# One transformer layer: convolution, GLA and MoBA mixing, FFN, gated embedding

A Trainium2 kernel in raw Bass, and a series of changes to it. Each change is traced through the code, then its result is given.

The sync engine streams weight chunks through `raw`, a ring of four slots. The scalar engine copies each chunk to `w_hi`, the vector engine puts the remainder in `w_lo`, and the tensor engine adds three products per tile (high by high, high by low, low by high) into `acc[0]` (PSUM banks 0 and 1) or `acc[1]` (banks 6 and 7). The counting semaphores `chunk_landed`, `chunk_high`, `chunk_split` and `chunk_used` carry each chunk from load to reuse of its slot, and `taken` hands an accumulator back once its sums have been read. Banks 2 to 5 (`fa`, `fb`) hold transposes and smaller products, and the feed-forward part uses all eight banks as `wide`. The last four groups gate the embedding product with a `Tanh`, add it to `xtok` and store the result from `fin`.

## The inputs

The reference program's inputs, by name, type and shape:

~~~text
x: float32 [1, 256, 2048]
p: float32 [1, 1, 256, 256]
norm_mix_g: float32 [1, 2048]
w_in: float32 [1, 2048, 5648]
conv_w: float32 [1, 31, 512]
conv_b: float32 [1, 512]
conv_ln_g: float32 [1, 512]
conv_ln_b: float32 [1, 512]
w_conv_out: float32 [1, 512, 2048]
gla_w_a2: float32 [1, 16, 256]
gla_b_a: float32 [1, 256]
gla_norm_g: float32 [1, 128]
w_gla_out: float32 [1, 512, 2048]
moba_q_norm_g: float32 [1, 128]
moba_k_norm_g: float32 [1, 128]
w_moba_out: float32 [1, 1024, 2048]
w_gate: float32 [1, 2048, 6144]
b_gate: float32 [1, 6144]
w_out: float32 [1, 2048, 2048]
norm_ffn_g: float32 [1, 2048]
w_up: float32 [1, 2048, 11264]
ffn_conv_w: float32 [1, 3, 11264]
w_down: float32 [1, 5632, 2048]
norm_ple_g: float32 [1, 2048]
w_ple_gate: float32 [1, 2048, 2048]
w_ple: float32 [1, 256, 2048]
~~~

## The kernel

This version passes the check below. Parts that the changes do not touch are left out, as marked.

~~~python
import numpy as np
import concourse.bass as bass
from concourse import mybir
F32 = mybir.dt.float32
F32R = mybir.dt.float32r
ALU = mybir.AluOpType
ACT = mybir.ActivationFunctionType
AX_X = mybir.AxisListType.X
P = 128
D = 2048
S = 256
TT = S // P
KD = D // P
EPS = 1e-6
CONV_CH = D // 4
TAPS = 31
GLA_HEADS, GLA_DK, GLA_DV, GLA_RANK, GLA_TAU, GLA_CHUNK = 4, 64, 128, 16, 16.0, 64
HEADS, HD = 8, 128
PLE = 256
FFN = 5632
FT = FFN // P
FFN_TAPS = 3
RING = 4
W = 512
CH = 1024
QD = 4
C_VAL, C_GATE, C_QK, C_GV, C_GR, C_GA, C_MQ, C_MK, C_MV = 0, 512, 1024, 1536, 2048, 2560, 2576, 3600, 4624
GROUPS = []
# ... lines 29 to 42 left out
DOWN1 = UP1 + 16 * PAIRS1
UP2 = DOWN1 + 4 * K1 // 2
DOWN2 = UP2 + 16 * PAIRS2
PLEG = DOWN2 + 4 * K2 // 2
END = PLEG + 32
GROUP_AT = {}
for _n, (_name, _g, _c0, _k) in enumerate(GROUPS):
    for _j in range(_k):
        GROUP_AT[_c0 + _j] = (_name, _g, _j, _k, _n)
FIRST = {(name, g): c0 for name, g, c0, _ in GROUPS}
LAST = {(name, g): c0 + k - 1 for name, g, c0, k in GROUPS}
NUMBER = {(name, g): n for n, (name, g, _, _) in enumerate(GROUPS)}
N_STRAIGHT = len(GROUPS)
PAR = 10
GLU = 19
DECAY = 28
SILU_R = LAST["gr", 0] + 5
CONV_LN = 57
GLA = 70
MOBA = FIRST["yB", 0]
U_H = 0
U_A = U_H + 8
U_B = U_A + 1
U_C = U_B + 1
U_P = U_C + HEADS
U_M = U_P + 1
U_X1 = U_M + 4
U_F = U_X1 + 4
U_X2 = U_F + PAIRS1 + PAIRS2
R_MIX, R_CB, R_LG, R_LB, R_GLA, R_Q, R_K, R_FFN, R_PLE, R_ALL = 0, 16, 20, 24, 28, 29, 30, 31, 47, 63
START = 8
STAT_CONV = 8
MASKED = -1e30
def trunk(nc, x, p, norm_mix_g, w_in, conv_w, conv_b, conv_ln_g, conv_ln_b, w_conv_out,
# ... lines 77 to 79 left out
    KB = 1024
    base = (nc.sbuf_base + KB - 1) // KB * KB
    top = [base]
    def at(name, shape, dtype, offset):
        return nc.alloc_sbuf_tensor_at(name, shape, dtype, offset=offset)
    def new(name, shape, dtype=F32):
        n = 4 * int(np.prod(shape[1:]))
        t = at(name, shape, dtype, top[0])
        top[0] += (n + 63) // 64 * 64
        return t
# ... lines 90 to 112 left out
    def ar(name, shape, kb, dtype=F32):
        return at(name, shape, dtype, arena + int(kb * KB))
# ... lines 115 to 163 left out
    fin = ar("fin", [P, 2, TT, W], 36.5)
    psum = nc.alloc_psum_tensor("psum", [P, 8, 512], F32)
    acc = [psum[:, b:b + 2, :].rearrange("p b (j s) -> p (b j) s", j=2) for b in (0, 6)]
    fa = psum[:, 2:4, :]
    fb = psum[:, 4:6, :]
    wide = [psum[:, QD * i:QD * i + QD, :] for i in range(2)]
    def flat(t):
        return t[:].rearrange("p a b -> p (a b)")
    def sem(name):
        return nc.alloc_semaphore(name)
    chunk_landed = [sem(f"chunk_landed{i}") for i in range(RING)]
    chunk_high, chunk_split, chunk_used = sem("chunk_high"), sem("chunk_split"), sem("chunk_used")
    taken = [sem("taken0"), sem("taken1")]
    unit_full, unit_high, unit_split = sem("unit_full"), sem("unit_high"), sem("unit_split")
    x_landed = [sem(f"x_landed{q}") for q in range(4)]
    x_first, first_high, first_split = sem("x_first"), sem("first_high"), sem("first_split")
    gain_landed, par_landed, p_landed = sem("gain_landed"), sem("par_landed"), sem("p_landed")
    out_landed = [sem("out_landed0"), sem("out_landed1")]
    consts = sem("consts")
    ms_ready, rs_ready = sem("ms_ready"), sem("rs_ready")
    gain_turned, gain_ready, par_turned, par_ready = (
        sem(n) for n in ("gain_turned", "gain_ready", "par_turned", "par_ready"))
    ssq_ready = sem("ssq_ready")
    xq_turned = sem("xq_turned")
    rx_ready = sem("rx_ready")
    glu_ready, glu_turned, glu_taken = sem("glu_ready"), sem("glu_turned"), sem("glu_taken")
    gqk_turned, gqk_ready = sem("gqk_turned"), sem("gqk_ready")
    gr_ready, gr_turned, gr_taken = sem("gr_ready"), sem("gr_turned"), sem("gr_taken")
    rs_spread, rb_ready = sem("rs_spread"), sem("rb_ready")
    act_step, dve_step, pool_step = sem("act_step"), sem("dve_step"), sem("pool_step")
    la_sums, la_abs, la_exp, la_ready = sem("la_sums"), sem("la_abs"), sem("la_exp"), sem("la_ready")
    bc_sums, bc_ready = sem("bc_sums"), sem("bc_ready")
    conv_ready, mean_sums, xc_ready, xcsq_ready, var_sums, yh_ready, ytanh_ready = (
        sem(n) for n in ("conv_ready", "mean_sums", "xc_ready", "xcsq_ready", "var_sums", "yh_ready", "ytanh_ready"))
    xcsq_folded = sem("xcsq_folded")
    norm_sums, k_scaled, qk_turned, qk_taken = (sem(n) for n in ("norm_sums", "k_scaled", "qk_turned", "qk_taken"))
    exps_wanted, exps_ready, level_ready, level_sums, att_ready = (
        sem(n) for n in ("exps_wanted", "exps_ready", "level_ready", "level_sums", "att_ready"))
    gla_o, gla_osq, gla_oss, gla_r = sem("gla_o"), sem("gla_osq"), sem("gla_oss"), sem("gla_r")
    sc_sums, sc_ready, sc_exp, pr_ready, pr_turned, pT_ready, pv_sums = (
        sem(n) for n in ("sc_sums", "sc_ready", "sc_exp", "pr_ready", "pr_turned", "pT_ready", "pv_sums"))
    gate_ready, gate_merged = sem("gate_ready"), sem("gate_merged")
    bias_landed = [sem("bias_landed0"), sem("bias_landed1")]
    m_turned = sem("m_turned")
    p_turned = sem("p_turned")
    x_turned = sem("x_turned")
    tap_ready, cg_ready, tg_ready = sem("tap_ready"), sem("cg_ready"), sem("tg_ready")
    r2_ready, pg_ready, out_ready = sem("r2_ready"), sem("pg_ready"), sem("out_ready")
    tile0_sums, tile_gate = sem("tile0_sums"), sem("tile_gate")
    cv_ready = sem("cv_ready")
    rB_taken, low_sums, up_scaled = sem("rB_taken"), sem("low_sums"), sem("up_scaled")
    def filled(u):
        return u + 1 - U_A
    def unit_dst(u):
        if u == U_A:
            return a_hi[:], a_lo[:], 4
        if u == U_B:
            return o_hi[:], o_lo[:], 4
        if u < U_P:
            return c_hi[:, u - U_C:u - U_C + 1, :], c_lo[:, u - U_C:u - U_C + 1, :], 1
        if u == U_P:
            return p_hi[:], p_lo[:], 2
        if u < U_X1:
            k = 4 * (u - U_M)
            return m_hi[:, k:k + 4, :], m_lo[:, k:k + 4, :], 4
        raise AssertionError(u)
    def tokens(a):
        return a[:].rearrange("p (t j) s -> p t (j s)", t=TT)
    def turned(g):
        return (fa if g % 2 == 0 else fb)[:].rearrange("p b (j s) -> p (b j) s", j=2)
    def wait_taken(eng, n):
        eng.wait_ge(taken[n % 2], n // 2 + 1)
    NG_UP1 = N_STRAIGHT
    NG_DOWN1 = NG_UP1 + 2 * PAIRS1
    NG_UP2 = NG_DOWN1 + 4
    NG_DOWN2 = NG_UP2 + 2 * PAIRS2
    NG_PLEG = NG_DOWN2 + 4
    assert NG_UP1 % 2 == 0
    rows = [(norm_mix_g[0], R_MIX), (conv_b[0], R_CB), (conv_ln_g[0], R_LG), (conv_ln_b[0], R_LB),
            (gla_norm_g[0], R_GLA), (moba_q_norm_g[0], R_Q), (moba_k_norm_g[0], R_K),
            (norm_ffn_g[0], R_FFN), (norm_ple_g[0], R_PLE)]
    par_dmas = len(rows) + 1 + FFN_TAPS + 2
    block = nc.Block()
    block.__enter__()
    @block.sync
    def _(sp):
        def chunk(c, src, k, i=None, step=0):
            if i is not None:
                sp.wait_ge(chunk_split, i * step + (c - RING + 1))
            elif c >= RING:
                sp.wait_ge(chunk_split, c - RING + 1)
            sp.dma_start(raw[:, c % RING, :].rearrange("p (k n) -> p k n", k=k),
                         src.rearrange("(k p) n -> p k n", p=P)).then_inc(chunk_landed[c % RING], 16)
        wi, wg = w_in[0], w_gate[0]
        cols = {"val": C_VAL, "gate": C_GATE, "qk": C_QK, "gv": C_GV, "gr": C_GR, "mq": C_MQ,
                "mk": C_MK, "mq2": C_MQ + W, "mk2": C_MK + W}
        for name, g, c0, n in GROUPS:
            if name == "gB" and g == 1:
                sp.wait_ge(chunk_used, FIRST["gB", 0])
                sp.dma_start(ptok[:], p[0, 0].rearrange("(t p) n -> p t n", p=P)).then_inc(p_landed, 16)
            if name in ("gA", "gB", "gC"):
                k = 4 * "ABC".index(name[1]) + g
                if k >= 2:
                    wait_taken(sp, NUMBER["g" + "ABC"[(k - 2) // 4], (k - 2) % 4])
                sp.dma_start(bias[:, k % 2, :], b_gate[0, k * W:(k + 1) * W].unsqueeze(0).broadcast_to([P, W])).then_inc(bias_landed[k % 2], 16)
            for j in range(n):
                c = c0 + j
                if c < 2:
                    k = slice(2 * c * P, 2 * c * P + 2 * P)
                    sp.dma_start(xtok[:, :, k], x[0, :, k].rearrange("(t p) n -> p t n", p=P)).then_inc((x_first, x_landed[0])[c], 16)
                elif c < START and c % 2 == 0:
                    q = c // 2
# ... lines 276 to 289 left out
        def up(c0, pairs, pair0):
            with sp.Fori(0, pairs) as i:
                for part in range(2):
                    for j in range(8):
                        chunk(c0 + 8 * part + j,
                              w_up[0][j * 256:(j + 1) * 256, bass.ds(i * W + (part * FFN + pair0 * W), W)],
                              2, i, 16)
        def down(c0, kt, kt0):
            n = kt // 2
            with sp.Fori(0, 2) as i:
                for half in range(2):
                    for j in range(n):
                        chunk(c0 + half * n + j,
                              w_down[0][(kt0 + 2 * j) * P:(kt0 + 2 * j + 2) * P, bass.ds(i * 2 * W + half * W, W)],
                              2, i, 2 * n)
        up(UP1, PAIRS1, 0)
        down(DOWN1, K1, 0)
        up(UP2, PAIRS2, PAIRS1)
        down(DOWN2, K2, K1)
        with sp.Fori(0, 2) as i:
            for half in range(2):
                for j in range(8):
                    chunk(PLEG + 8 * half + j,
                          w_ple_gate[0][j * 256:(j + 1) * 256, bass.ds(i * 2 * W + half * W, W)], 2, i, 16)
        for g in range(4):
            for t in range(TT):
                if t == 0 or g == 3:
                    sp.wait_ge(out_ready, g + t + 1)
                sp.dma_start(out[0, t * P:(t + 1) * P, g * W:(g + 1) * W], fin[:, g % 2, t, :]).then_inc(out_landed[g % 2], 16)
        for s in range(2):
            sp.wait_ge(out_landed[s], 16 * 2 * TT)
    @block.gpsimd
    def _(pool):
        nc.gpsimd.memset(ones[:], 1.0).then_inc(pool_step, 1)
        nc.gpsimd.memset(small[:, 15:16], -0.5).then_inc(pool_step, 1)
        pool.wait_ge(pool_step, 2)
        nc.gpsimd.affine_select(out=ident[:], in_=ones[:], compare_op=ALU.is_equal, fill=0.0, base=0,
                                pattern=[[-1, P]], channel_multiplier=1).then_inc(consts, 1)
        def rsqrt(n, cols, at=0):
            pool.wait_ge(ms_ready, n)
            nc.gpsimd.tensor_tensor(ms[:, at:at + cols], ms[:, at:at + cols], small[:, 15:16].to_broadcast([P, cols]),
                                    ALU.pow).then_inc(rs_ready, 1)
        n = 2
        nc.gpsimd.memset(cmask[:], 0.0).then_inc(pool_step, 1)
        n += 1
        pool.wait_ge(pool_step, n)
        for b in (0, 2):
            nc.gpsimd.affine_select(out=cmask[:, b, :], in_=cmask[:, b, :], compare_op=ALU.is_ge, fill=MASKED,
                                    base=0, pattern=[[-1, P]], channel_multiplier=1).then_inc(pool_step, 1)
            n += 1
        for v, r in rows:
            pool.dma_start(pst[r:r + v.shape[0] // P, 0, :], v.rearrange("(r p) -> r p", p=P)).then_inc(par_landed, 16)
        pool.dma_start(pst[0:TAPS * QD, 1, :], conv_w[0].rearrange("w (j p) -> (w j) p", p=P)).then_inc(par_landed, 16)
        for k in range(FFN_TAPS):
            pool.dma_start(pst[0:2 * FT, 2 + k, :], ffn_conv_w[0, k].rearrange("(r p) -> r p", p=P)).then_inc(par_landed, 16)
        pool.dma_start(wa2[:], gla_w_a2[0]).then_inc(par_landed, 16)
        pool.dma_start(brow[:], gla_b_a).then_inc(par_landed, 16)
        nc.gpsimd.memset(tri[:], 1.0 / GLA_TAU).then_inc(pool_step, 1)
        n += 1
        pool.wait_ge(pool_step, n)
        blocks = tri[:].rearrange("p (b n) -> p b n", n=GLA_CHUNK)
        nc.gpsimd.affine_select(out=blocks, in_=blocks, compare_op=ALU.is_ge, fill=0.0, base=0,
                                pattern=[[-GLA_CHUNK, P // GLA_CHUNK], [0, GLA_CHUNK]],
                                channel_multiplier=1).then_inc(pool_step, 1)
        n += 1
        pool.wait_ge(pool_step, n)
        nc.gpsimd.affine_select(out=tri[:], in_=tri[:], compare_op=ALU.is_ge, fill=0.0, base=0,
                                pattern=[[1, P]], channel_multiplier=-1).then_inc(pool_step, 1)
        n += 1
        nc.gpsimd.memset(masks[:], 1.0).then_inc(pool_step, 1)
        n += 1
        for i in range(7):
            half = 1 << i
            v = masks[:, i, :].rearrange("p (b l) -> p b l", l=half)
            pool.wait_ge(pool_step, n)
            nc.gpsimd.affine_select(out=v, in_=v, compare_op=ALU.is_ge, fill=0.0, base=0,
                                    pattern=[[-2 * half, P // (2 * half)], [0, half]],
                                    channel_multiplier=1).then_inc(pool_step, 1)
            n += 1
            pool.wait_ge(pool_step, n)
            nc.gpsimd.affine_select(out=v, in_=v, compare_op=ALU.is_ge, fill=0.0, base=half - 1,
                                    pattern=[[2 * half, P // (2 * half)], [0, half]],
                                    channel_multiplier=-1).then_inc(pool_step if i < 6 else consts, 1)
            n += 1
        rsqrt(1, TT)
        for k, (cols, first) in enumerate(((8, 0), (8, 0), (TT, STAT_CONV), (8, 0), (8, 0), (8, 0), (TT, 0), (TT, 0))):
            rsqrt(2 + k, cols, first)
    @block.tensor
    def _(pe):
        def products(dst, stat_hi, stat_lo, mov_hi, mov_lo, first, last):
            nc.tensor.matmul(dst, stat_hi, mov_hi, start=first, stop=False, skip_group_check=True)
            nc.tensor.matmul(dst, stat_hi, mov_lo, start=False, stop=False, skip_group_check=True)
            return nc.tensor.matmul(dst, stat_lo, mov_hi, start=False, stop=last, skip_group_check=True)
        def wide_chunk(c, part, kt, first, last, i, step):
            pe.wait_ge(chunk_split, i * step + (c + 1))
            tiles = [(k, j, slice(k * W + j * P, k * W + (j + 1) * P)) for k in range(2) for j in range(QD)]
            for k, j, w in tiles:
                nc.tensor.matmul(wide[part][:, j, :], w_hi[:, c % RING, w], h_both[:, kt + k, :, :].rearrange("p h s -> p (h s)"),
                                 start=first and k == 0, stop=False, skip_group_check=True)
            for k, j, w in tiles:
                mm = nc.tensor.matmul(wide[part][:, j, S:2 * S], w_lo[:, c % RING, w], h_hi[:, kt + k, :],
                                      start=False, stop=last and k == 1, skip_group_check=True)
            mm.then_inc(chunk_used, 1)
        def token_chunk(c, s, a_h, a_l, kt, first, last, i=None, step=0):
            pe.wait_ge(chunk_split, c + 1 if i is None else i * step + (c + 1))
            dst = flat(acc[s])
            for t in range(TT):
                for k in range(2):
                    o = dst[:, t * W:(t + 1) * W]
                    w = slice(k * W, (k + 1) * W)
                    sh, sl = a_h[:, kt + k, t * P:(t + 1) * P], a_l[:, kt + k, t * P:(t + 1) * P]
                    nc.tensor.matmul(o, sh, w_hi[:, c % RING, w], start=first and k == 0, stop=False, skip_group_check=True)
                    nc.tensor.matmul(o, sh, w_lo[:, c % RING, w], start=False, stop=False, skip_group_check=True)
                    mm = nc.tensor.matmul(o, sl, w_hi[:, c % RING, w], start=False, stop=last and k == 1, skip_group_check=True)
                if c == END - 1 and t < TT - 1:
                    mm.then_inc(tile0_sums, 1)
            mm.then_inc(chunk_used, 1)
        def column_sums(dst, src, n, k):
            for j in range(k):
                mm = nc.tensor.matmul(dst, ones[:], src[:, j, :n], start=j == 0, stop=j == k - 1, skip_group_check=True)
            return mm
        def turn_qk(k):
            if k:
                pe.wait_ge(qk_taken, k)
            else:
                pe.wait_ge(gr_taken, 1)
            if k % 2 == 0:
                wait_taken(pe, NUMBER[("mq", "mq2")[k // 2], 0])
            else:
                pe.wait_ge(k_scaled, k // 2 + 1)
            src = (gt, ktok)[k % 2]
            dst = turned(0)
            for j in range(QD):
# ... lines 423 to 425 left out
        def token_sums(dst, src):
            for j in range(QD):
                for t in range(TT):
                    mm = nc.tensor.matmul(dst[:, 2 * j + t:2 * j + t + 1], src[:, j, t * P:(t + 1) * P], ones[:, 0:1],
                                          start=True, stop=True, skip_group_check=True)
            return mm
        def token_total(dst, src):
            for t in range(TT):
                mm = nc.tensor.matmul(dst[:, t:t + 1], src[:, t * P:(t + 1) * P], ones[:, 0:1],
                                      start=True, stop=True, skip_group_check=True)
            return mm
        def spread(n, dst, k, first=0):
            pe.wait_ge(rs_ready, n)
            for j in range(k):
# ... lines 440 to 447 left out
        pe.wait_ge(gain_landed, 16)
        nc.tensor.transpose(acc[0][:, 0, 0:KD], pst[0:KD, 5, :], ident[0:KD, 0:KD]).then_inc(gain_turned, 1)
        def turn_tokens(dst, src, at=0, blocks=range(QD)):
            for j in blocks:
                for t in range(TT):
                    mm = nc.tensor.transpose(dst[:, j, t * P:(t + 1) * P], src[:, t, at + j * P:at + (j + 1) * P], ident[:])
            return mm
        def turn_input(q):
            pe.wait_ge(x_landed[q], 16)
            if q >= 2:
                pe.wait_ge(unit_split, U_H + 2 * (q - 2) + 2)
            turn_tokens(turned(q), xtok, q * W).then_inc(xq_turned, 1)
        def first_chunk():
            pe.wait_ge(unit_split, U_H + 1)
            for k in range(2):
                pe.wait_ge((first_split, chunk_split)[k], 1)
                for t in range(TT):
                    o = flat(acc[0])[:, t * W:(t + 1) * W]
# ... lines 466 to 470 left out
                if k == 0:
                    pe.wait_ge(x_landed[0], 16)
                    turn_tokens(turned(0), xtok, 0, (2, 3)).then_inc(xq_turned, 1)
            mm.then_inc(chunk_used, 1)
        pe.wait_ge(x_first, 16)
        turn_tokens(turned(0), xtok, 0, (0, 1)).then_inc(xq_turned, 1)
        levels = {GLA: 0}
        levels.update({GLA + 5 + 4 * n: n for n in range(1, 9)})
# ... lines 479 to 504 left out
        def scores(h):
# ... lines 506 to 512 left out
            nc.tensor.matmul(fa[:, h % 2, 0:P], mq[:, h, 0:P], mk[:, h, 0:P], start=True, stop=True,
                             skip_group_check=True).then_inc(sc_sums, 1)
        def turn_probs(h):
            pe.wait_ge(pr_ready, h + 1)
            if h >= 1:
                pe.wait_ge(pT_ready, h)
            for b in range(3):
                mm = nc.tensor.transpose(fb[:, 0, b * P:(b + 1) * P], sc[:, h % 2, b * P:(b + 1) * P], ident[:])
            mm.then_inc(pr_turned, 1)
        def probs_v(h):
            pe.wait_ge(pT_ready, h + 1)
            if h == 0:
                for n in (0, 1):
                    wait_taken(pe, NUMBER["mv", n])
            else:
                pe.wait_ge(unit_full, filled(U_C + h - 1))
            nc.tensor.matmul(fb[:, 1, 0:S], mv[:, 0, h * HD:(h + 1) * HD], pT[:, h % 2, 0:S], start=True, stop=False, skip_group_check=True)
            nc.tensor.matmul(fb[:, 1, P:S], mv[:, 1, h * HD:(h + 1) * HD], pT[:, h % 2, S:S + P], start=False, stop=True,
                             skip_group_check=True).then_inc(pv_sums, 1)
        def turn_x(g, number, busy):
            wait_taken(pe, number)
# ... lines 534 to 549 left out
        for c in range(UP1):
            name, g, j, n, number = GROUP_AT[c]
            s = number % 2
            if j == 0:
                if c == 0:
                    pe.wait_ge(gain_ready, 1)
                if number >= 2:
                    wait_taken(pe, number - 2)
            first, last = j == 0, j == n - 1
            if name in ("val", "gate", "qk", "gv", "gr", "mq", "mk", "mq2", "mk2", "mv", "gA", "gB", "gC"):
                if c == 0:
                    first_chunk()
                else:
                    if c < START:
                        pe.wait_ge(unit_split, U_H + c + 1)
                    token_chunk(c, s, h_hi, h_lo, 2 * j, first, last)
            elif name == "alow":
                pe.wait_ge(chunk_split, c + 1)
                for k in range(8):
                    w = slice(k * P, (k + 1) * P)
                    mm = products(acc[s][:, 0, :], w_hi[:, c % RING, w], w_lo[:, c % RING, w], h_hi[:, 8 * j + k, :],
                                  h_lo[:, 8 * j + k, :], first and k == 0, last and k == 7)
                mm.then_inc(chunk_used, 1)
            elif name == "yA":
                pe.wait_ge(unit_split, U_A + 1)
                token_chunk(c, s, a_hi, a_lo, 2 * j, first, last)
            elif name == "yB":
                pe.wait_ge(unit_split, U_B + 1)
                token_chunk(c, s, o_hi, o_lo, 2 * j, first, last)
            elif name == "yC":
                pe.wait_ge(unit_split, U_C + 2 * j + 2)
# ... lines 581 to 666 left out
            for q in range(4):
                if c == LAST["gC", q] + 2:
                    turn_m(q)
                if c == LAST["wout", q] + 1:
                    turn_x(q, NUMBER["wout", q], U_X1 + q - 1 if q >= 2 else None)
        def pair(c0, group0, i, opening):
            for part in range(2):
                if opening and part == 1:
                    pe.wait_ge(rB_taken, 1)
                pe.wait_ge(taken[part], i + group0 // 2)
                for j in range(8):
                    if opening and part == 0 and j % 2 == 0:
# ... lines 679 to 682 left out
        def up(c0, pairs, group0, opening):
            if opening:
                pair(c0, group0, 0, True)
            with pe.Fori(1 if opening else 0, pairs) as i:
                pair(c0, group0, i, False)
# ... lines 688 to 718 left out
    def _(act):
        A = nc.scalar
        act.dma_start(pst[0:KD, 5, :], norm_mix_g[0].rearrange("(r p) -> r p", p=P)).then_inc(gain_landed, 16)
        highs = [0]
        def earlier():
            act.wait_ge(chunk_high, highs[0])
        def high(c, i=None, step=0):
            highs[0] = c + 1 if i is None else i * step + (c + 1)
            if i is None:
                act.wait_ge(chunk_landed[c % RING], 16 * (c // RING + 1))
                if c >= RING:
                    act.wait_ge(chunk_used, c - RING + 1)
            else:
                act.wait_ge(chunk_landed[c % RING], i * (16 * step // RING) + 16 * (c // RING + 1))
                act.wait_ge(chunk_used, i * step + (c - RING + 1))
            A.copy(w_hi[:, c % RING, :], raw[:, c % RING, :]).then_inc(chunk_high, 1)
        def unit_to_high(u, src, dst, need=None):
            act.wait_ge(unit_full, filled(u) if need is None else need)
            A.copy(dst, src).then_inc(unit_high, 1)
        def unit(u):
            hi, _, n = unit_dst(u)
            unit_to_high(u, full[:, u % 2, 0:n, :], hi)
        act.wait_ge(consts, 1)
        A.activation(rB[:, 0:P], ones[:], ACT.Tanh).then_inc(act_step, 1)
        act.wait_ge(gain_ready, 1)
        for c in range(START):
            q = c // 2
            if c:
                high(c)
            act.wait_ge(xq_turned, q + 2 if c else 1)
            for k in (2 * c, 2 * c + 1):
                last = A.mul(h_hi[:, k, :], turned(q)[:, k % QD, :], par[:, R_MIX + k:R_MIX + k + 1])
# ... lines 751 to 761 left out
        def x_squares(g, number):
            wait_taken(act, number)
            for t in range(TT):
                last = A.activation(sqx[:, t, :], xtok[:, t, g * W:(g + 1) * W], ACT.Square, accum_out=small[:, 4 * t + g:4 * t + g + 1])
            last.then_inc(ssq_ready, 1)
        def x_high(g, n, gain):
            act.wait_ge(x_turned, n + 1)
            for j in range(QD):
                k = QD * g + j
                last = A.mul(h_hi[:, k, :], turned(g)[:, j, :], par[:, gain + k:gain + k + 1])
            last.then_inc(unit_high, 1)
        def m_high(g):
            act.wait_ge(m_turned, g + 1)
            A.copy(m_hi[:, QD * g:QD * g + QD, :], turned(g)).then_inc(unit_high, 1)
        def take(number, dst, src, scale=None):
            if scale is None:
                return A.copy(dst, src).then_inc(taken[number % 2], 1)
            return A.mul(dst, src, scale).then_inc(taken[number % 2], 1)
        def take_scaled(number, dst, col):
            src = tokens(acc[number % 2])
            for t in range(TT):
                last = A.mul(dst[:, t, :], src[:, t, :], rx[:, col + t:col + t + 1])
            return last
        def each_token(func, dst, src, col):
            for t in range(TT):
                last = A.activation(dst[:, t, :], src[:, t, :], func, scale=rx[:, col + t:col + t + 1])
            return last
        for c in range(START, UP1 + 12):
# ... lines 790 to 793 left out
            if e in GROUP_AT and e == LAST[GROUP_AT[e][:2]] and not (GROUP_AT[e][0] == "ple" and e == c - RING):
# ... lines 795 to 802 left out
                elif name == "gate":
                    each_token(ACT.Tanh, tokens(tanhg), tokens(a), TT).then_inc(taken[number % 2], 1)
                elif name == "qk":
                    take_scaled(number, gqk[:].rearrange("p (t n) -> p t n", t=TT), 0).then_inc(taken[number % 2], 1)
# ... lines 807 to 819 left out
                elif name == "mv":
                    if g == 0:
                        act.wait_ge(qk_turned, 4)
                    take_scaled(number, mv[:, :, g * W:(g + 1) * W], 0).then_inc(taken[number % 2], 1)
                elif name == "yA":
                    take(number, merged[:, :, g * W:(g + 1) * W], tokens(a), 0.5)
# ... lines 826 to 831 left out
                elif name in ("gA", "gB", "gC"):
                    wait_taken(act, number)
                    A.activation(gt[:], gt[:], ACT.Tanh, scale=0.5).then_inc(gate_ready, 1)
                elif name == "ple":
                    take(number, ple[:, :, g * W:(g + 1) * W], flat(a).rearrange("p (t n) -> p t n", t=TT), 0.5)
# ... lines 837 to 846 left out
            if c == LAST["qk", 0] + 7:
                earlier()
                act.wait_ge(gqk_turned, 1)
                A.mul(gqk[:, 0:2 * S], fa[:, 0, :], GLA_DK ** -0.5)
                A.copy(gqk[:, 2 * S:4 * S], fa[:, 1, :]).then_inc(gqk_ready, 1)
            if c == LAST["gr", 0] + 9:
                earlier()
# ... lines 854 to 869 left out
            if c == GLA:
                earlier()
                act.wait_ge(yh_ready, 1)
                A.activation(tanhg[:], val[:], ACT.Tanh).then_inc(ytanh_ready, 1)
            if c == GLA + 3:
                earlier()
# ... lines 876 to 881 left out
            if c == GLA + 46:
                earlier()
                act.wait_ge(gla_o, 1)
                A.activation(tmpg[:], fa[:].rearrange("p b n -> p (b n)"), ACT.Square).then_inc(gla_osq, 1)
            if c == GLA + 54:
                earlier()
# ... lines 888 to 922 left out
        def low_part(k, dst, i, used):
            act.wait_ge(chunk_used, used)
            earlier()
            A.copy(dst[:, :, 2:], wide[k][:, :, S:2 * S]).then_inc(low_sums, 1)
        def taps0(src, dst, col, i, need):
            act.wait_ge(up_scaled, need)
            earlier()
            for j in range(QD):
                last = A.mul(dst[:, j, :], src[:, j, 2:2 + S], fw[:, 2, bass.ds(i * QD + (col + j), 1)])
            last.then_inc(tap_ready, 1)
        def up(c0, pairs, group0, pair0, u0):
            with act.Fori(0, pairs) as i:
# ... lines 935 to 941 left out
                earlier()
                A.activation(tg[:], cg[:], ACT.Tanh).then_inc(tg_ready, 1)
                for k in range(15, 20):
                    high(c0 + k, i, 16)
# ... lines 946 to 952 left out
                for k in range(23, 28):
                    high(c0 + k, i, 16)
        def down(c0, kt):
            n = kt // 2
            with act.Fori(0, 2) as i:
                for k in range(12, 12 + 2 * n):
                    high(c0 + k, i, 2 * n)
# ... lines 960 to 963 left out
        for c in range(DOWN2 + 12, END + 4):
# ... lines 965 to 972 left out
                if c == DOWN2 + n * g + n + 4:
                    earlier()
                    x_high(g, 4 + g, R_PLE)
            for g in range(3):
                if c == PLEG + 8 * g + (13 if g == 0 else 11):
                    number = NG_PLEG + g
                    act.wait_ge(chunk_used, PLEG + 8 * g + 8)
                    act.wait_ge(r2_ready, 1)
                    if g:
                        act.wait_ge(pg_ready, g)
                    for t in range(TT):
                        last = A.activation(gt2[:, t, :], flat(acc[number % 2])[:, t * W:(t + 1) * W], ACT.Tanh,
                                            scale=small[:, 14 - t:15 - t])
                    last.then_inc(taken[number % 2], 1)
        act.wait_ge(pg_ready, 3)
        for t in range(TT):
            if t == 0:
                act.wait_ge(tile0_sums, 1)
            else:
                act.wait_ge(chunk_used, END)
            A.activation(gt2[:, t, :], flat(acc[(NG_PLEG + 3) % 2])[:, t * W:(t + 1) * W], ACT.Tanh,
                         scale=small[:, 14 - t:15 - t]).then_inc(tile_gate, 1)
    @block.vector
    def _(dve):
        V = nc.vector
        steps = [0]
        def step(ins):
            ins.then_inc(dve_step, 1)
            steps[0] += 1
        def sync():
            dve.wait_ge(dve_step, steps[0])
        splits = [0]
        def earlier():
            dve.wait_ge(chunk_split, splits[0])
        def split(c, i=None, step=0):
            splits[0] = c + 1 if i is None else i * step + (c + 1)
            dve.wait_ge(chunk_high, c + 1 if i is None else i * step + (c + 1))
            V.tensor_tensor(w_lo[:, c % RING, :], raw[:, c % RING, :], w_hi[:, c % RING, :].bitcast(F32),
                            ALU.subtract).then_inc(chunk_split, 1)
        def unit(u):
            hi, lo, n = unit_dst(u)
            dve.wait_ge(unit_high, u + 1)
            V.tensor_tensor(lo, full[:, u % 2, 0:n, :], hi.bitcast(F32), ALU.subtract).then_inc(unit_split, 1)
        def quad(a):
            return a.unsqueeze(1).broadcast_to([P, QD, S])
        def fold(dst, src):
            return V.tensor_reduce(dst, src.rearrange("p j s -> p s j"), AX_X, ALU.add)
        dve.wait_ge(gain_turned, 1)
        V.tensor_copy(par[:, 0:KD], acc[0][:, 0, 0:KD]).then_inc(gain_ready, 1)
        def first_half(w, high_done, split_done):
            dve.wait_ge(high_done, 1)
            V.tensor_tensor(w_lo[:, 0, w], raw[:, 0, w], w_hi[:, 0, w].bitcast(F32), ALU.subtract).then_inc(split_done, 1)
        for c in range(START):
            if c:
# ... lines 1027 to 1035 left out
        def x_add(g, last_chunk, number):
            dve.wait_ge(chunk_used, last_chunk + 1)
            v = xtok[:, :, g * W:(g + 1) * W]
            V.tensor_tensor(v, v, tokens(acc[number % 2]), ALU.add).then_inc(taken[number % 2], 1)
        def x_low(g, u, gain):
            dve.wait_ge(unit_high, u + 1)
            for j in range(QD):
                k = QD * g + j
                last = V.scalar_tensor_tensor(h_lo[:, k, :], turned(g)[:, j, :], par[:, gain + k:gain + k + 1],
                                              h_hi[:, k, :].bitcast(F32), ALU.mult, ALU.subtract)
            last.then_inc(unit_split, 1)
        def gate_sum(k, last_chunk, number):
            dve.wait_ge(chunk_used, last_chunk + 1)
            dve.wait_ge(bias_landed[k % 2], 16 * (k // 2 + 1))
            for t in range(TT):
# ... lines 1051 to 1053 left out
        def m_low(g):
            dve.wait_ge(unit_high, U_M + g + 1)
            m = slice(QD * g, QD * g + QD)
            V.tensor_tensor(m_lo[:, m, :], turned(g), m_hi[:, m, :].bitcast(F32), ALU.subtract).then_inc(unit_split, 1)
        def x_mean(n):
            dve.wait_ge(ssq_ready, n)
            step(V.tensor_reduce(ms[:, 0:TT], small[:, 0:4 * TT].rearrange("p (t q) -> p t q", t=TT), AX_X, ALU.add))
            sync()
            V.tensor_scalar(ms[:, 0:TT], ms[:, 0:TT], 1.0 / D, EPS, ALU.mult, ALU.add).then_inc(ms_ready, 1)
        def glu():
            wait_taken(dve, NUMBER["val", 0])
            wait_taken(dve, NUMBER["gate", 0])
            step(V.memset(apad[:, :, 0:TAPS - 1], 0.0))
            V.scalar_tensor_tensor(val[:], tanhg[:], 1.0, val[:], ALU.add, ALU.mult).then_inc(glu_ready, 1)
# ... lines 1068 to 1103 left out
        def level_scale(n):
            dve.wait_ge(exps_ready, n)
            dve.wait_ge(level_sums, n)
            V.tensor_tensor(lqk[:, 0:2 * S], gqk[:, 0:2 * S], ex[:], ALU.mult)
            V.tensor_tensor(lqk[:, 2 * S:4 * S], gqk[:, 2 * S:4 * S], ex[:], ALU.mult).then_inc(level_ready, 1)
# ... lines 1109 to 1134 left out
        for c in range(START, UP1 + 12):
# ... lines 1136 to 1161 left out
            if c == LAST["alow", 0] + RING:
                earlier()
                dve.wait_ge(rb_ready, 1)
                dve.wait_ge(chunk_used, LAST["alow", 0] + 1)
                V.tensor_tensor(alow[:], acc[NUMBER["alow", 0] % 2][0:GLA_RANK, 0, :], rB[0:GLA_RANK, :],
                                ALU.mult).then_inc(taken[NUMBER["alow", 0] % 2], 1)
# ... lines 1168 to 1323 left out
            if c == FIRST["gC", 0] + 8:
                earlier()
                dve.wait_ge(p_turned, 1)
                V.tensor_copy(full[:, U_P % 2, 0:2, :].rearrange("p j s -> p (j s)"), fa[:, 0, :]).then_inc(unit_full, 1)
            if c == FIRST["gC", 0] + 10:
                earlier()
# ... lines 1330 to 1349 left out
        def up(c0, pairs, group0, pair0, u0, d0):
            with dve.Fori(0, pairs) as i:
                def scaled(k, dst, i, count, groups):
                    dve.wait_ge(low_sums, count)
                    V.tensor_tensor(dst[:, :, 2:], wide[k][:, :, 0:S], dst[:, :, 2:], ALU.add).then_inc(taken[k], 1)
                    dve.wait_ge(taken[k], groups)
                    V.tensor_tensor(dst[:, :, 2:], dst[:, :, 2:], quad(rB[:]), ALU.mult).then_inc(up_scaled, 1)
                def conv(src, dst, col, taps):
                    dve.wait_ge(tap_ready, i * 2 + taps)
                    for j in range(QD):
                        last = V.scalar_tensor_tensor(dst[:, j, :], src[:, j, 1:1 + S], fw[:, 1, bass.ds(i * QD + (col + j), 1)],
                                                      dst[:, j, :], ALU.mult, ALU.add)
                    last.then_inc(dve_step, 1)
                def conv2(src, dst, col, count, done):
                    dve.wait_ge(dve_step, i * 2 + count)
                    for j in range(QD):
                        last = V.scalar_tensor_tensor(dst[:, j, :], src[:, j, 0:S], fw[:, 0, bass.ds(i * QD + (col + j), 1)],
                                                      dst[:, j, :], ALU.mult, ALU.add)
                    last.then_inc(done, 1)
                dve.wait_ge(chunk_split, i * 16 + (c0 + 12))
                scaled(0, upg, i, i * 2 + (2 * pair0 + 1), i + (group0 // 2 + 1))
                split(c0 + 12, i, 16)
# ... lines 1372 to 1401 left out
        with dve.Fori(0, 2) as i:
            for k in range(12, 12 + 2 * n):
                split(DOWN1 + k, i, 2 * n)
                for half in range(2):
                    if k == half * n + n + 3:
                        earlier()
                        dve.wait_ge(chunk_used, i * (2 * n) + (DOWN1 + half * n + n))
                        v = xtok[:, :, bass.ds(i * 2 * W + half * W, W)]
                        V.tensor_tensor(v, v, tokens(acc[half]), ALU.add).then_inc(taken[half], 1)
        d0 = up(UP2, PAIRS2, NG_UP2, PAIRS1, U_F + PAIRS1, d0)
        steps[0] = d0
        n = K2 // 2
        for c in range(DOWN2 + 12, END + 5):
# ... lines 1415 to 1430 left out
                dve.wait_ge(rs_ready, 9)
                V.tensor_scalar(small[:, 14:15], ms[:, 0:1], 0.5, None, ALU.mult)
                V.tensor_scalar(small[:, 13:14], ms[:, 1:2], 0.5, None, ALU.mult).then_inc(r2_ready, 1)
            for g in range(3):
                if c == PLEG + 8 * g + (14 if g == 0 else 12):
                    number = NG_PLEG + g
                    cols = slice(g * W, (g + 1) * W)
                    wait_taken(dve, number)
                    if g >= 2:
                        dve.wait_ge(out_landed[g % 2], 16 * TT)
                    V.scalar_tensor_tensor(fin[:, g % 2, :, :], gt2[:], 1.0, ple[:, :, cols], ALU.add, ALU.mult).then_inc(pg_ready, 1)
                    dve.wait_ge(pg_ready, g + 1)
                    V.tensor_tensor(fin[:, g % 2, :, :], fin[:, g % 2, :, :], xtok[:, :, cols], ALU.add).then_inc(out_ready, 1)
        cols = slice(3 * W, 4 * W)
        dve.wait_ge(out_landed[1], 16 * TT)
        for t in range(TT):
            dve.wait_ge(tile_gate, t + 1)
            V.scalar_tensor_tensor(fin[:, 1, t, :], gt2[:, t, :], 1.0, ple[:, t, cols], ALU.add, ALU.mult).then_inc(pg_ready, 1)
            dve.wait_ge(pg_ready, 4 + t)
            V.tensor_tensor(fin[:, 1, t, :], fin[:, 1, t, :], xtok[:, t, cols], ALU.add).then_inc(out_ready, 1)
    block.__exit__(None, None, None)
_INS = ["x", "p", "norm_mix_g", "w_in", "conv_w", "conv_b", "conv_ln_g", "conv_ln_b", "w_conv_out",
        "gla_w_a2", "gla_b_a", "gla_norm_g", "w_gla_out", "moba_q_norm_g", "moba_k_norm_g", "w_moba_out",
        "w_gate", "b_gate", "w_out", "norm_ffn_g", "w_up", "ffn_conv_w", "w_down",
        "norm_ple_g", "w_ple_gate", "w_ple"]
def kernel(**inputs):
    import concourse.bacc as bacc
    from concourse.bass_utils import run_bass_kernel_spmd
    nc = bacc.Bacc("TRN2", target_bir_lowering=False, num_devices=1)
    arrays, args = {}, []
    for name in _INS:
        a = np.ascontiguousarray(inputs[name])
        arrays[f"in_{name}"] = a
        args.append(nc.dram_tensor(f"in_{name}", a.shape, mybir.dt.from_np(a.dtype), kind="ExternalInput").ap())
    out = nc.dram_tensor("out_0", (1, S, D), F32, kind="ExternalOutput").ap()
# ... lines 1466 to 1469 left out
~~~

## The check

Each version is built for the chip and then run in the instruction-level simulator with its race detector on. The run must end, and the outputs must be finite and agree with the reference within bounds. A version can fail by a data race (a PSUM bank conflict among them), a semaphore race, a deadlock, NaN or inf, wrong values, a read of memory that it has not written, or a refusal by the build. The simulator fills memory that was never written with NaN and refuses most reads of bytes that still belong to an earlier tile.

## Change 1, to the kernel above

This one passes the check and is taken as given; a later change starts from it.

~~~diff
--- before.py
+++ after.py
@@ -176,6 +176,7 @@
     taken = [sem("taken0"), sem("taken1")]
     unit_full, unit_high, unit_split = sem("unit_full"), sem("unit_high"), sem("unit_split")
     x_landed = [sem(f"x_landed{q}") for q in range(4)]
+    halves_swapped = sem("halves_swapped")
     x_first, first_high, first_split = sem("x_first"), sem("first_high"), sem("first_split")
     gain_landed, par_landed, p_landed = sem("gain_landed"), sem("par_landed"), sem("p_landed")
     out_landed = [sem("out_landed0"), sem("out_landed1")]
@@ -403,6 +404,33 @@
                     mm = nc.tensor.matmul(o, sl, w_hi[:, c % RING, w], start=False, stop=last and k == 1, skip_group_check=True)
                 if c == END - 1 and t < TT - 1:
                     mm.then_inc(tile0_sums, 1)
+            mm.then_inc(chunk_used, 1)
+        def half_chunk(c, s, j, kt, first, last):
+            pe.wait_ge(chunk_split, c + 1)
+            dst = flat(acc[s])
+            upper, lower = slice(0, 64), slice(64, P)
+            def terms(t, r):
+                for k in range(2):
+                    w = slice(k * W, (k + 1) * W)
+                    sh, sl = h_hi[r, kt + k, t * P:(t + 1) * P], h_lo[r, kt + k, t * P:(t + 1) * P]
+                    yield k, sh, w_hi[r, c % RING, w]
+                    yield k, sh, w_lo[r, c % RING, w]
+                    if k == 0:
+                        yield k, sl, w_hi[r, c % RING, w]
+            def whole(t, stop):
+                return nc.tensor.matmul(dst[:, t * W:(t + 1) * W], h_lo[:, kt + 1, t * P:(t + 1) * P], w_hi[:, c % RING, W:2 * W],
+                                        start=False, stop=stop, skip_group_check=True)
+            order = (0, 1) if j % 2 == 0 else (1, 0)
+            for half, turn in enumerate(order):
+                if half:
+                    pe.wait_ge(halves_swapped, j + 1)
+                for i, pair in enumerate(zip(terms(turn, upper), terms(1 - turn, lower))):
+                    for t, (k, stat, mov) in zip((turn, 1 - turn), pair):
+                        mm = nc.tensor.matmul(dst[:, t * W:(t + 1) * W], stat, mov, start=first and half == 0 and i == 0, stop=False,
+                                              skip_group_check=True)
+                if half == 0:
+                    mm.then_inc(halves_swapped, 1)
+                mm = whole(turn, last)
             mm.then_inc(chunk_used, 1)
         def column_sums(dst, src, n, k):
             for j in range(k):
~~~

## Change 2, to the kernel above

~~~diff
--- before.py
+++ after.py
@@ -55,6 +55,7 @@
 N_STRAIGHT = len(GROUPS)
 PAR = 10
 GLU = 19
+LAST_PARTS = ((0, 0, W), (1, 0, W // 2), (1, W // 2, W // 2))
 DECAY = 28
 SILU_R = LAST["gr", 0] + 5
 CONV_LN = 57
@@ -209,7 +210,7 @@
     x_turned = sem("x_turned")
     tap_ready, cg_ready, tg_ready = sem("tap_ready"), sem("cg_ready"), sem("tg_ready")
     r2_ready, pg_ready, out_ready = sem("r2_ready"), sem("pg_ready"), sem("out_ready")
-    tile0_sums, tile_gate = sem("tile0_sums"), sem("tile_gate")
+    part_sums, tile_gate = sem("part_sums"), sem("tile_gate")
     cv_ready = sem("cv_ready")
     rB_taken, low_sums, up_scaled = sem("rB_taken"), sem("low_sums"), sem("up_scaled")
     def filled(u):
@@ -231,6 +232,11 @@
         return a[:].rearrange("p (t j) s -> p t (j s)", t=TT)
     def turned(g):
         return (fa if g % 2 == 0 else fb)[:].rearrange("p b (j s) -> p (b j) s", j=2)
+    def last_sums(i):
+        t, c0, n = LAST_PARTS[i]
+        if i == len(LAST_PARTS) - 1:
+            return fa[:, 0, 0:n]
+        return flat(acc[(NG_PLEG + 3) % 2])[:, t * W + c0:t * W + c0 + n]
     def wait_taken(eng, n):
         eng.wait_ge(taken[n % 2], n // 2 + 1)
     NG_UP1 = N_STRAIGHT
@@ -311,13 +317,16 @@
                 for j in range(8):
                     chunk(PLEG + 8 * half + j,
                           w_ple_gate[0][j * 256:(j + 1) * 256, bass.ds(i * 2 * W + half * W, W)], 2, i, 16)
-        for g in range(4):
+        for g in range(3):
             for t in range(TT):
-                if t == 0 or g == 3:
-                    sp.wait_ge(out_ready, g + t + 1)
+                if t == 0:
+                    sp.wait_ge(out_ready, g + 1)
                 sp.dma_start(out[0, t * P:(t + 1) * P, g * W:(g + 1) * W], fin[:, g % 2, t, :]).then_inc(out_landed[g % 2], 16)
-        for s in range(2):
-            sp.wait_ge(out_landed[s], 16 * 2 * TT)
+        for i, (t, c0, n) in enumerate(LAST_PARTS):
+            sp.wait_ge(out_ready, 4 + i)
+            sp.dma_start(out[0, t * P:(t + 1) * P, 3 * W + c0:3 * W + c0 + n], fin[:, 1, t, c0:c0 + n]).then_inc(out_landed[1], 16)
+        sp.wait_ge(out_landed[0], 16 * 2 * TT)
+        sp.wait_ge(out_landed[1], 16 * (TT + len(LAST_PARTS)))
     @block.gpsimd
     def _(pool):
         nc.gpsimd.memset(ones[:], 1.0).then_inc(pool_step, 1)
@@ -393,16 +402,17 @@
         def token_chunk(c, s, a_h, a_l, kt, first, last, i=None, step=0):
             pe.wait_ge(chunk_split, c + 1 if i is None else i * step + (c + 1))
             dst = flat(acc[s])
-            for t in range(TT):
+            parts = [(t, 0, W) for t in range(TT)] if c < END - 8 else LAST_PARTS
+            for i_, (t, c0, cols) in enumerate(parts):
                 for k in range(2):
-                    o = dst[:, t * W:(t + 1) * W]
-                    w = slice(k * W, (k + 1) * W)
+                    o = last_sums(i_) if c >= END - 8 else dst[:, t * W:(t + 1) * W]
+                    w = slice(k * W + c0, k * W + c0 + cols)
                     sh, sl = a_h[:, kt + k, t * P:(t + 1) * P], a_l[:, kt + k, t * P:(t + 1) * P]
                     nc.tensor.matmul(o, sh, w_hi[:, c % RING, w], start=first and k == 0, stop=False, skip_group_check=True)
                     nc.tensor.matmul(o, sh, w_lo[:, c % RING, w], start=False, stop=False, skip_group_check=True)
                     mm = nc.tensor.matmul(o, sl, w_hi[:, c % RING, w], start=False, stop=last and k == 1, skip_group_check=True)
-                if c == END - 1 and t < TT - 1:
-                    mm.then_inc(tile0_sums, 1)
+                if c == END - 1 and i_ < len(parts) - 1:
+                    mm.then_inc(part_sums, 1)
             mm.then_inc(chunk_used, 1)
         def column_sums(dst, src, n, k):
             for j in range(k):
@@ -985,12 +995,12 @@
                                             scale=small[:, 14 - t:15 - t])
                     last.then_inc(taken[number % 2], 1)
         act.wait_ge(pg_ready, 3)
-        for t in range(TT):
-            if t == 0:
-                act.wait_ge(tile0_sums, 1)
+        for i, (t, c0, cols) in enumerate(LAST_PARTS):
+            if i < len(LAST_PARTS) - 1:
+                act.wait_ge(part_sums, i + 1)
             else:
                 act.wait_ge(chunk_used, END)
-            A.activation(gt2[:, t, :], flat(acc[(NG_PLEG + 3) % 2])[:, t * W:(t + 1) * W], ACT.Tanh,
+            A.activation(gt2[:, t, c0:c0 + cols], flat(acc[(NG_PLEG + 3) % 2])[:, t * W + c0:t * W + c0 + cols], ACT.Tanh,
                          scale=small[:, 14 - t:15 - t]).then_inc(tile_gate, 1)
     @block.vector
     def _(dve):
@@ -1443,11 +1453,12 @@
                     V.tensor_tensor(fin[:, g % 2, :, :], fin[:, g % 2, :, :], xtok[:, :, cols], ALU.add).then_inc(out_ready, 1)
         cols = slice(3 * W, 4 * W)
         dve.wait_ge(out_landed[1], 16 * TT)
-        for t in range(TT):
-            dve.wait_ge(tile_gate, t + 1)
-            V.scalar_tensor_tensor(fin[:, 1, t, :], gt2[:, t, :], 1.0, ple[:, t, cols], ALU.add, ALU.mult).then_inc(pg_ready, 1)
-            dve.wait_ge(pg_ready, 4 + t)
-            V.tensor_tensor(fin[:, 1, t, :], fin[:, 1, t, :], xtok[:, t, cols], ALU.add).then_inc(out_ready, 1)
+        for i, (t, c0, n) in enumerate(LAST_PARTS):
+            dve.wait_ge(tile_gate, i + 1)
+            part = slice(cols.start + c0, cols.start + c0 + n)
+            V.scalar_tensor_tensor(fin[:, 1, t, c0:c0 + n], gt2[:, t, c0:c0 + n], 1.0, ple[:, t, part], ALU.add, ALU.mult).then_inc(pg_ready, 1)
+            dve.wait_ge(pg_ready, 4 + i)
+            V.tensor_tensor(fin[:, 1, t, c0:c0 + n], fin[:, 1, t, c0:c0 + n], xtok[:, t, part], ALU.add).then_inc(out_ready, 1)
     block.__exit__(None, None, None)
 _INS = ["x", "p", "norm_mix_g", "w_in", "conv_w", "conv_b", "conv_ln_g", "conv_ln_b", "w_conv_out",
         "gla_w_a2", "gla_b_a", "gla_norm_g", "w_gla_out", "moba_q_norm_g", "moba_k_norm_g", "w_moba_out",
~~~

The change splits the last output group into the three `LAST_PARTS`, with `last_sums` choosing where `token_chunk` accumulates each, and carries the parts through gate, sum and store. Two things are to be checked: whether `fa` is free of earlier readers when the last group first writes it, and whether each closing `Tanh` reads the PSUM columns where `token_chunk` accumulated that part.

For even `g`, `turned(g)` is `fa`. `x_high(g, 4 + g, R_PLE)` reads it into `h_hi`, and `x_low`, after `unit_high`, reads it into `h_lo`. Each gate group contracts over all sixteen tiles, so group 0's matmuls already consume what those instructions write. Chunk `END - 8`, where the last group first writes `fa`, stands 24 chunks after `PLEG` on the tensor queue, so these readers are done.

`NG_PLEG` is even, so the last group uses `acc[1]`, banks 6 and 7. `last_sums` gives part 0 bank 6, part 1 columns 0 to 255 of bank 7, and part 2 `fa[:, 0, 0:n]` in bank 2. The closing `A.activation` reads `t * W + c0:t * W + c0 + cols` of `acc[1]`: for part 2, columns 256 to 511 of bank 7.

No matmul of this group writes there. The Trainium skill, "PSUM — Partial Sum Buffer", says a starting matmul clears bits, and unwritten bytes keep old data: here gate group 1's sums. Rows 128 to 255, columns 1792 to 2047 of `out` get a wrong gate.

Verdict: it gives wrong values.

Result: the version gave wrong values.

~~~text
output 0 (1, 256, 2048): relative error 8.027e-02 (under 2e-2 is asked for); farthest at (0, 231, 1883): 1.9179298877716064 for 6.078608989715576
~~~

## Change 3, to the kernel above

~~~diff
--- before.py
+++ after.py
@@ -55,6 +55,7 @@
 N_STRAIGHT = len(GROUPS)
 PAR = 10
 GLU = 19
+LAST_PARTS = ((0, 0, W), (1, 0, W // 2), (1, W // 2, W // 2))
 DECAY = 28
 SILU_R = LAST["gr", 0] + 5
 CONV_LN = 57
@@ -209,7 +210,7 @@
     x_turned = sem("x_turned")
     tap_ready, cg_ready, tg_ready = sem("tap_ready"), sem("cg_ready"), sem("tg_ready")
     r2_ready, pg_ready, out_ready = sem("r2_ready"), sem("pg_ready"), sem("out_ready")
-    tile0_sums, tile_gate = sem("tile0_sums"), sem("tile_gate")
+    part_sums, tile_gate = sem("part_sums"), sem("tile_gate")
     cv_ready = sem("cv_ready")
     rB_taken, low_sums, up_scaled = sem("rB_taken"), sem("low_sums"), sem("up_scaled")
     def filled(u):
@@ -231,6 +232,11 @@
         return a[:].rearrange("p (t j) s -> p t (j s)", t=TT)
     def turned(g):
         return (fa if g % 2 == 0 else fb)[:].rearrange("p b (j s) -> p (b j) s", j=2)
+    def last_sums(i):
+        t, c0, n = LAST_PARTS[i]
+        if i == len(LAST_PARTS) - 1:
+            return fa[:, 0, 0:n]
+        return flat(acc[(NG_PLEG + 3) % 2])[:, t * W + c0:t * W + c0 + n]
     def wait_taken(eng, n):
         eng.wait_ge(taken[n % 2], n // 2 + 1)
     NG_UP1 = N_STRAIGHT
@@ -311,13 +317,16 @@
                 for j in range(8):
                     chunk(PLEG + 8 * half + j,
                           w_ple_gate[0][j * 256:(j + 1) * 256, bass.ds(i * 2 * W + half * W, W)], 2, i, 16)
-        for g in range(4):
+        for g in range(3):
             for t in range(TT):
-                if t == 0 or g == 3:
-                    sp.wait_ge(out_ready, g + t + 1)
+                if t == 0:
+                    sp.wait_ge(out_ready, g + 1)
                 sp.dma_start(out[0, t * P:(t + 1) * P, g * W:(g + 1) * W], fin[:, g % 2, t, :]).then_inc(out_landed[g % 2], 16)
-        for s in range(2):
-            sp.wait_ge(out_landed[s], 16 * 2 * TT)
+        for i, (t, c0, n) in enumerate(LAST_PARTS):
+            sp.wait_ge(out_ready, 4 + i)
+            sp.dma_start(out[0, t * P:(t + 1) * P, 3 * W + c0:3 * W + c0 + n], fin[:, 1, t, c0:c0 + n]).then_inc(out_landed[1], 16)
+        sp.wait_ge(out_landed[0], 16 * 2 * TT)
+        sp.wait_ge(out_landed[1], 16 * (TT + len(LAST_PARTS)))
     @block.gpsimd
     def _(pool):
         nc.gpsimd.memset(ones[:], 1.0).then_inc(pool_step, 1)
@@ -393,16 +402,17 @@
         def token_chunk(c, s, a_h, a_l, kt, first, last, i=None, step=0):
             pe.wait_ge(chunk_split, c + 1 if i is None else i * step + (c + 1))
             dst = flat(acc[s])
-            for t in range(TT):
+            parts = [(t, 0, W) for t in range(TT)] if c < END - 8 else LAST_PARTS
+            for i_, (t, c0, cols) in enumerate(parts):
                 for k in range(2):
-                    o = dst[:, t * W:(t + 1) * W]
-                    w = slice(k * W, (k + 1) * W)
+                    o = last_sums(i_) if c >= END - 8 else dst[:, t * W:(t + 1) * W]
+                    w = slice(k * W + c0, k * W + c0 + cols)
                     sh, sl = a_h[:, kt + k, t * P:(t + 1) * P], a_l[:, kt + k, t * P:(t + 1) * P]
                     nc.tensor.matmul(o, sh, w_hi[:, c % RING, w], start=first and k == 0, stop=False, skip_group_check=True)
                     nc.tensor.matmul(o, sh, w_lo[:, c % RING, w], start=False, stop=False, skip_group_check=True)
                     mm = nc.tensor.matmul(o, sl, w_hi[:, c % RING, w], start=False, stop=last and k == 1, skip_group_check=True)
-                if c == END - 1 and t < TT - 1:
-                    mm.then_inc(tile0_sums, 1)
+                if c == END - 1 and i_ < len(parts) - 1:
+                    mm.then_inc(part_sums, 1)
             mm.then_inc(chunk_used, 1)
         def column_sums(dst, src, n, k):
             for j in range(k):
@@ -985,12 +995,12 @@
                                             scale=small[:, 14 - t:15 - t])
                     last.then_inc(taken[number % 2], 1)
         act.wait_ge(pg_ready, 3)
-        for t in range(TT):
-            if t == 0:
-                act.wait_ge(tile0_sums, 1)
+        for i, (t, c0, cols) in enumerate(LAST_PARTS):
+            if i < len(LAST_PARTS) - 1:
+                act.wait_ge(part_sums, i + 1)
             else:
                 act.wait_ge(chunk_used, END)
-            A.activation(gt2[:, t, :], flat(acc[(NG_PLEG + 3) % 2])[:, t * W:(t + 1) * W], ACT.Tanh,
+            A.activation(gt2[:, t, c0:c0 + cols], last_sums(i), ACT.Tanh,
                          scale=small[:, 14 - t:15 - t]).then_inc(tile_gate, 1)
     @block.vector
     def _(dve):
@@ -1443,11 +1453,12 @@
                     V.tensor_tensor(fin[:, g % 2, :, :], fin[:, g % 2, :, :], xtok[:, :, cols], ALU.add).then_inc(out_ready, 1)
         cols = slice(3 * W, 4 * W)
         dve.wait_ge(out_landed[1], 16 * TT)
-        for t in range(TT):
-            dve.wait_ge(tile_gate, t + 1)
-            V.scalar_tensor_tensor(fin[:, 1, t, :], gt2[:, t, :], 1.0, ple[:, t, cols], ALU.add, ALU.mult).then_inc(pg_ready, 1)
-            dve.wait_ge(pg_ready, 4 + t)
-            V.tensor_tensor(fin[:, 1, t, :], fin[:, 1, t, :], xtok[:, t, cols], ALU.add).then_inc(out_ready, 1)
+        for i, (t, c0, n) in enumerate(LAST_PARTS):
+            dve.wait_ge(tile_gate, i + 1)
+            part = slice(cols.start + c0, cols.start + c0 + n)
+            V.scalar_tensor_tensor(fin[:, 1, t, c0:c0 + n], gt2[:, t, c0:c0 + n], 1.0, ple[:, t, part], ALU.add, ALU.mult).then_inc(pg_ready, 1)
+            dve.wait_ge(pg_ready, 4 + i)
+            V.tensor_tensor(fin[:, 1, t, c0:c0 + n], fin[:, 1, t, c0:c0 + n], xtok[:, t, part], ALU.add).then_inc(out_ready, 1)
     block.__exit__(None, None, None)
 _INS = ["x", "p", "norm_mix_g", "w_in", "conv_w", "conv_b", "conv_ln_g", "conv_ln_b", "w_conv_out",
         "gla_w_a2", "gla_b_a", "gla_norm_g", "w_gla_out", "moba_q_norm_g", "moba_k_norm_g", "w_moba_out",
~~~

The change computes the last output group in the three `LAST_PARTS`, with `last_sums` naming the PSUM region of each part for both `token_chunk` and the closing `Tanh`. Two things are to be checked: whether earlier readers of `fa` have finished before the last group first writes it, and whether no matmul still writes the bank of a part that `part_sums` has released to `Tanh`.

`fa` is `turned(g)` for `g` 0 and 2. The scalar engine reads it in `x_high(g, 4 + g, R_PLE)` and the vector engine in `x_low`; each such instruction writes a tile of `h_hi` or `h_lo`. Gate group 0 contracts over all sixteen tiles, so its matmuls need those instructions finished. The last group first writes `fa` in chunk `END - 8`, 24 chunks later on the same queue, so the readers are done.

`last_sums` puts part 0 in bank 6, part 1 in bank 7 and part 2 in bank 2, so no two parts share a bank or its `start`. In chunk `END - 1` the sixth matmul of parts 0 and 1 increments `part_sums`. The Trainium skill, "TensorE: Matmul & The Clock Gate", has matmuls complete in program order, so 1 means bank 6 is final and 2 means bank 7 is; later matmuls go to other banks. Part 2 waits for `chunk_used` at `END`.

`Tanh` reads the same `last_sums(i)`. Downstream, `pg_ready` and `out_ready` reach 4, 5 and 6 as awaited, and `out_landed[1]` ends at 16 × 5 = 80.

Verdict: it passes the check.

Result: the version passed the check.

## Change 4, on top of change 1

~~~diff
--- before.py
+++ after.py
@@ -590,7 +590,10 @@
                 else:
                     if c < START:
                         pe.wait_ge(unit_split, U_H + c + 1)
-                    token_chunk(c, s, h_hi, h_lo, 2 * j, first, last)
+                    if name == "mv" and g == 0:
+                        half_chunk(c, s, j, 2 * j, first, last)
+                    else:
+                        token_chunk(c, s, h_hi, h_lo, 2 * j, first, last)
             elif name == "alow":
                 pe.wait_ge(chunk_split, c + 1)
                 for k in range(8):
~~~

The change sends the chunks of the first `mv` group through `half_chunk` instead of `token_chunk`. Two things are to be checked: whether the wait on `halves_swapped` and the alternating `order` keep matmuls on `upper` and `lower` rows from writing one bank of `acc[s]` at once, and whether `terms` and `whole` add each product once over all rows, with `start` only on each bank's first write.

Token tile `t` occupies one bank of `acc[s]`, 512 fp32 columns. For even `j` the first half writes tile 0 from `upper` and tile 1 from `lower`, and the second half swaps them. The last paired matmul before the swap raises `halves_swapped` to j + 1, which `pe.wait_ge(halves_swapped, j + 1)` awaits. The Trainium skill, "PSUM — Partial Sum Buffer", has matmuls complete in program order, so every earlier pair has landed. For odd `j`, `order` (1, 0) begins with the rows each bank's pairs ended on, so no swap falls between chunks. `whole` spans all 128 rows and is no row tile beside another.

`terms` yields five products, three at `k` 0 and two at `k` 1; each tile takes them once from `upper` and once from `lower`. `whole` adds the sixth, `h_lo` by `w_hi` at `k` 1, as `token_chunk` does. `start` needs `first`, `half == 0` and `i == 0`: one matmul per bank, covering 128 output partitions. In the last chunk one tile's `stop` precedes its `lower` terms; that page gives the flag no effect.

Verdict: it passes the check.

Result: the version passed the check.
